# A change to a kernel

A Trainium2 kernel in raw Bass. Each change is traced through the code before it is run; then its result is given, and at the end why.

## The inputs

From the reference program:

~~~python
D_MODEL = 1024
BATCH = 1
SEQ = 256
DEPTH = 1
DEC_BATCH = 8
DEC_SEQ = 4
PAST_LEN = 2048
PAGE_SIZE = 128
D_MIX = D_MODEL
S5_WIDTH = D_MIX // 4
S5_GROUP = 16
S5_GROUPS = S5_WIDTH // S5_GROUP
S5_STATE = 64
RG_WIDTH = D_MIX // 4
RG_BLOCKS = 8
RG_BLOCK = RG_WIDTH // RG_BLOCKS
RG_CONV = 4
RG_C = 8.0
ML_WIDTH = D_MIX // 2
ML_HEADS = 4
ML_DK = ML_WIDTH // ML_HEADS
ML_DV = ML_WIDTH // ML_HEADS
ML_CHUNK = 64
N_EXPERTS = 32
TOP_K = 4
D_FF = D_MODEL
SWIGLU_LIMIT = 7.0
SWIGLU_ALPHA = 1.702
MOE_BLOCK = 128
EPS = 1e-5
IN_SIZES = (S5_WIDTH, RG_WIDTH, RG_WIDTH, ML_WIDTH, ML_WIDTH, ML_WIDTH, ML_WIDTH, ML_HEADS, ML_HEADS)
N_IN = sum(IN_SIZES)
IN_SPLITS = tuple(int(s) for s in np.cumsum(IN_SIZES)[:-1])
kernel_name = "hybrid_s5_rglru_mlstm_moe_step"
F32 = jnp.float32
~~~

The reference program's inputs, by name, type and shape:

~~~text
x_prompt: float32 [1, 256, 1024]
x_sample: float32 [8, 4, 1024]
state_s5_re: float32 [1, 8, 16, 64]
state_s5_im: float32 [1, 8, 16, 64]
state_rg_h: float32 [1, 8, 256]
state_rg_conv: float32 [1, 8, 3, 256]
state_ml_c: float32 [1, 8, 4, 128, 128]
state_ml_n: float32 [1, 8, 4, 128]
state_ml_m: float32 [1, 8, 4]
norm1_g: float32 [1, 1024]
w_in: float32 [1, 1024, 2824]
s5_lambda_re: float32 [1, 16, 64]
s5_lambda_im: float32 [1, 16, 64]
s5_log_step: float32 [1, 16]
s5_b_re: float32 [1, 16, 64, 16]
s5_b_im: float32 [1, 16, 64, 16]
s5_c_re: float32 [1, 16, 16, 64]
s5_c_im: float32 [1, 16, 16, 64]
s5_d: float32 [1, 256]
s5_glu_w: float32 [1, 256, 256]
s5_glu_b: float32 [1, 256]
rg_conv_w: float32 [1, 4, 256]
rg_conv_b: float32 [1, 256]
rg_wa: float32 [1, 8, 32, 32]
rg_ba: float32 [1, 256]
rg_wx: float32 [1, 8, 32, 32]
rg_bx: float32 [1, 256]
rg_lambda: float32 [1, 256]
ml_gate_bias: float32 [1, 8]
ml_norm_g: float32 [1, 512]
w_out: float32 [1, 1024, 1024]
norm2_g: float32 [1, 1024]
router_w: float32 [1, 1024, 32]
router_b: float32 [1, 32]
exp_w1: float32 [1, 32, 1024, 2048]
exp_b1: float32 [1, 32, 2048]
exp_w2: float32 [1, 32, 1024, 1024]
exp_b2: float32 [1, 32, 1024]
final_norm_g: float32 [1024]
~~~

## The kernel

This version passes the check below. Parts that the changes do not touch are left out, as marked.

~~~python
from contextlib import ExitStack
import math
import concourse.bass as bass
from concourse import mybir
ALU = mybir.AluOpType
ACT = mybir.ActivationFunctionType
AX = mybir.AxisListType
F32 = mybir.dt.float32
BF16 = mybir.dt.bfloat16
I32 = mybir.dt.int32
U32 = mybir.dt.uint32
D = 1024
KD = D // 128
TP, NB, NT = 256, 8, 4
TS = NB * NT
T = TP + TS
TILES = [(0, 128), (128, 128), (256, 32)]
# ... lines 18 to 21 left out
NE, TOPK, FF = 32, 4, 1024
NPAIR = NE // 2
# ... lines 24 to 27 left out
CH = 4096
# ... lines 29 to 37 left out
FILLS, _fills_of = {}, [0] * 8
# ... lines 39 to 41 left out
        FILLS[name] = (b, _fills_of[b])
# ... lines 43 to 56 left out
_place(["nT", "wo2", "wo10", "h2T0", "h2T1", "h2T4", "h2T5", "wo11", "lg", "cum02", "h2T2", "h2T3", "lg1", "cum1"],
# ... lines 58 to 94 left out
def build_program(nc, a, o):
    ctx = ExitStack()
    with ctx:
        def sb(name, shape, dt=F32):
            return ctx.enter_context(nc.sbuf_tensor(name, shape, dt))
# ... lines 100 to 108 left out
        iota_e = sb("iota_e", [128, NE])
# ... lines 110 to 114 left out
        psum = ctx.enter_context(nc.psum_tensor("psum", [128, 8, 512], F32))
        def carve(base, shape):
            region, at = base
            n = math.prod(shape[1:])
            v = region[0:shape[0], at:at + n]
            if len(shape) == 3:
                v = v.rearrange("p (x y) -> p x y", x=shape[1])
            if len(shape) == 4:
                v = v.rearrange("p (x y z) -> p x y z", x=shape[1], y=shape[2])
            base[1] += n
            assert base[1] <= region.shape[1], (shape, base[1])
            return v
        mx = ExitStack()
        def ms(name, shape, dt=F32):
            return mx.enter_context(nc.sbuf_tensor(name, shape, dt))
# ... lines 130 to 137 left out
        rb = [rgb[:], 0]
        xc, rr, ri, rt, gate = (carve(rb, [128, 2, T]) for _ in range(5))
        hT = ms("hT", [128, KD, T])
# ... lines 141 to 168 left out
        v_tok, v2 = carve(ra, [128, 2, H, 129]), carve(ra, [128, 129])
        E, E2 = carve(ra, [128, H, 384]), carve(ra, [128, TS])
        qm = carve(ra, [128, H, NB * (TS + NT)])
        assert ra[1] <= CH
        ra[1] = CH
        kw, k2 = carve(ra, [128, 2, H, 128]), carve(ra, [128, 128])
        stS, smpS, scS = carve(ra, [128, H, 384]), carve(ra, [128, TS]), carve(ra, [128, H, TS])
        rb = [ring_a[:], 6 * CH + 2 * H * NB - NB * 129]
        assert H * NB + 4 * CH + ra[1] <= rb[1]
        vw = carve(rb, [128, NB, 129])
        rb = [ra[0], H * 129 * 3]
        pt1, pt2 = carve(rb, [128, J5, 128]), carve(rb, [128, J5, 128])
        b_in = carve(rb, [128, 2, J5, C5])
        b_t = carve(rb, [128, 2, J5, C5])
        BB = carve(rb, [128, 2 * J5, 2, C5])
        c_in = carve(rb, [128, 4, P5])
        CBk = carve(rb, [128, 4, 2 * P5])
        vrow, srow, prow = carve(rb, [128, 128]), carve(rb, [128, 128]), carve(rb, [128, 128])
        nuS = qkT[:, 0:9 * 129].rearrange("p (i v) -> p i v", v=129)
        rb = [ring_a[:], 0]
        c0 = carve(rb, [128, H * NB, 129]).rearrange("p (h b) v -> p h b v", h=H)
        rb = [ring[:, 3, :], 0]
        w_ir, s_first_two = carve(rb, [128, 2, 2, T]), carve(rb, [128, 2, 2, T])
        wB, wax = carve(rb, [128, 4, 128]), carve(rb, [128, 2, 2, 128])
        decay_1, xpS, wgate = carve(rb, [128, T]), carve(rb, [128, 2, NB, 3 + NT]), carve(rb, [128, KD, 32])
        gate_parts, part_sums = t_dve[:], sm[:, 18, :]
        rb = [x1[:].rearrange("p i n -> p (i n)"), 0]
        o_tok, o2 = carve(rb, [128, 2, 512]), carve(rb, [128, 128])
        bias_in = carve(rb, [128, 768])
        bias_parts = carve(rb, [128, 3 * 384]).bitcast(BF16).rearrange("p (w n) -> p w n", w=3)
        rb[1] = 9 * 128
        products = carve(rb, [128, 2, T])
        squares = products[:, 0, 0:128]
        rb[1] = 9 * 128 + 768
        decays = [t_dve[:], decay_1] + [carve(rb, [128, T]) for _ in range(4)]
        rb = [xn[:].rearrange("p i n -> p (i n)"), 0]
        cP = carve(rb, [128, H, 129])
        rb[1] = 0
        s_next_two = carve(rb, [128, 2, 2, T])
        rb[1] = 3 * D - (T + 10 * 128)
        assert rb[1] >= 2 * 2 * T
        s_of = lambda j: (s_first_two if j % 4 < 2 else s_next_two)[:, j % 2]
        rows, rtok, stage = carve(rb, [128, T]), carve(rb, [128, 3, 128]), carve(rb, [128, 7, 128])
        mx.close()
        ring_b = sb("ring_b", [128, 2, CH])
# ... lines 214 to 220 stand in the diff
        g2b, gfb = sb("g2b", [128, D]), sb("gfb", [128, D])
        lg = sb("lg", [128, 3, NE])
        top = sb("top", [128, 3, 8])
        topi = sb("topi", [128, 3, 8], U32)
        topf = sb("topf", [128, 3, 8])
        gk = sb("gk", [128, 3, 8])
        gts = sb("gts", [128, 3, NE])
        mskb = sb("mskb", [128, 3, NE], BF16)
        slot = sb("slot", [128, NPAIR + 1, 3, 2])
        sgate = sb("sgate", [128, NPAIR + 1, 3, 2])
        selb = sb("selb", [128, 2, SLOTS], BF16)
        xg = sb("xg", [128, KD, 2, 128])
        aT = sb("aT", [128, 8, 128])
        sgt = sb("sgt", [128, T])
        S = sb("S", [128, 2, 3, 2, SLOTS])
# ... lines 236 to 241 stand in the diff
        g2_halves, row_halves = halves_of(g2b[:]), [halves_of(xn[:, i, :]) for i in range(3)]
        parts0 = (g2_halves[0], row_halves[2][0], row_halves[0][1])
        parts1 = (g2_halves[1], row_halves[2][1], row_halves[0][0])
        parted = yb[:].bitcast(BF16).rearrange("p x (y n) -> p (x y) n", y=2)
        aT_bf = aT[:].rearrange("p c n -> p (c n)").bitcast(BF16)
        second2 = aT_bf[:, 0:D]
        S_first = aT_bf[:, D:D + 2 * 3 * 2 * SLOTS].rearrange("p (u i x s) -> p u i x s", u=2, i=3, x=2)
        def half_of(v, h):
            return v[:, 512 * h:512 * h + 512]
        def by_chunk(v):
            return v.rearrange("p (k j s) -> p k s j", k=2, s=2)
        def chunks(part):
            return part.rearrange("p (k s j) -> p k s j", k=2, s=2)
        Sb = S[:].rearrange("p u i x s -> p (u i x s)").bitcast(BF16)[:, 0:2 * 3 * 2 * SLOTS].rearrange(
            "p (u i x s) -> p u i x s", u=2, i=3, x=2)
        sems = {}
        def sem(name):
            if name not in sems:
                sems[name] = ctx.enter_context(nc.semaphore(name))
            return sems[name]
# ... lines 262 to 270 left out
            assert counted[line] == VALUES[name][counted[name] - 1], (line, name)
            return sem(line)
        filled = [sem(f"filled{b}") for b in range(8)]
        drained = [sem(f"drained{b}") for b in range(8)]
        def bank(name):
            return psum[:, FILLS[name][0], :]
        def await_fill(eng, name):
            eng.wait_ge(filled[FILLS[name][0]], FILLS[name][1] + 1)
        def await_bank(pe, name):
            if FILLS[name][1]:
                pe.wait_ge(drained[FILLS[name][0]], FILLS[name][1])
        def ends_fill(ins, name):
            ins.then_inc(filled[FILLS[name][0]], 1)
        def vec(name, k=None):
            r, n = VEC[name]
# ... lines 286 to 291 stand in the diff
            return ring[:, s, 0:KD * n].rearrange("p (k n) -> p k n", k=KD)
        WCH = [(U0, 512), (GR0, 512), (1024, 512), (1536, 512), (2048, 512), (2560, 256)]
        W1_STEPS, STEPS = KD, 12
        DEPTH = 8
        UNITS = [(0, 0), (1, 0), (0, 1), (1, 1), (2, None)]
        END_UNITS = [(0, 0), (0, 1), (1, 0), (1, 1), (2, None)]
        ADDED = (2, 4, 8)
        ADDS = 8
        SPARE = 4
        def step_slot(il, opening=False):
            s = il if opening and il < SPARE else (il - 1) % DEPTH
            return s, (ring[:, s, :] if s < 6 else ring_b[:, s - 6, :])
        def slot_filled(il, opening=False):
            s = step_slot(il, opening)[0]
            return sem(f"step_loaded{s}"), 16 if opening and il < SPARE else 16 * ((il - 1) // DEPTH) + 16
# ... lines 307 to 310 left out
        def load_vector(eng, name, src):
            r, n = VEC[name]
            eng.dma_start(vrow[r:r + n, :], src).then_inc(sem("vec_loaded"), 16)
        @block.sync
        def _(sp):
            def load_step(pair, il, narrow=False, end=False, opening=False):
                which = il % STEPS
                s, place = step_slot(il, opening)
                w1, x, kk = which < W1_STEPS, which % 2, which // 2
                if narrow:
                    place = place.rearrange("p (x n) -> p x n", x=2)
                    if w1:
                        src = a["exp_w1"][0][bass.ds(pair * 2, 2), 256 * kk:256 * kk + 256, :].rearrange("x (p s) n -> p x s n", s=2)[:, :, x]
                    else:
                        f0 = 512 * (kk - W1_STEPS // 2)
                        src = a["exp_w2"][0][bass.ds(pair * 2, 2), f0:f0 + 512, :].rearrange("x (p q s) n -> p x q (s n)", q=2, s=2)[:, :, x]
                elif w1:
                    src = a["exp_w1"][0][bass.ds(pair * 2 + x, 1), 256 * kk:256 * kk + 256, :].rearrange("x (p s) n -> p (x s n)", s=2)
                else:
                    f0 = 512 * (kk - W1_STEPS // 2)
                    src = a["exp_w2"][0][bass.ds(pair * 2 + x, 1), f0:f0 + 512, :].rearrange("x (p s) n -> p (x s n)", s=4)
                if end:
                    sp.dma_start(place[:, :, 0:1024], src[:, :, 0:1024]).then_inc(slot_filled(il)[0], 16)
                    sp.dma_start(place[:, :, 1024:2048], src[:, :, 1024:2048]).then_inc(sem("end_filled"), 16)
                else:
# ... lines 336 to 344 stand in the diff
            for i in range(2):
                sp.dma_start(xn[:, i, :], a["x_prompt"][0, 128 * i:128 * i + 128, :]).then_inc(sem(f"x_loaded{i}"), 16)
            sp.dma_start(xn[0:TS, 2, :], a["x_sample"].rearrange("b t n -> (b t) n")).then_inc(sem("x_loaded2"), 16)
            for name, src in VECTORS[4:]:
                load_vector(sp, name, src)
            for c in range(6):
                if c == 1:
                    for x, name in enumerate(("s5_b_re", "s5_b_im")):
                        for gg in range(2):
                            sp.dma_start(b_in[64 * gg:64 * gg + 64, x], a[name][0].rearrange("(j g) p c -> g p j c", g=2)[gg]).then_inc(sem("b_loaded"), 16)
                    for x, name in enumerate(("s5_c_re", "s5_c_im")):
                        for tt in range(2):
                            sp.dma_start(c_in[:, 2 * x + tt, :], a[name][0, 8 * tt:8 * tt + 8].rearrange("g c p -> (g c) p")).then_inc(sem("c_loaded"), 16)
                    for x, name in enumerate(("state_s5_re", "state_s5_im")):
# ... lines 359 to 389 left out
            load_step(0, 7, narrow=True, opening=True)
# ... lines 391 to 394 left out
            load_step(0, 1, narrow=True, opening=True)
# ... lines 396 to 400 left out
            sp.wait_ge(*at("y3_ready", H + 1))
            load_step(0, 8, narrow=True, opening=True)
            sp.wait_ge(*at("c_prompt", 2))
            sp.wait_ge(*at("c0_used", 1))
            sp.wait_ge(*at("vw_ready", 8))
            load_step(0, 5, narrow=True, opening=True)
            sp.wait_ge(sem("m_stored"), 32)
            sp.dma_start(g2b[:], spread(a["norm2_g"][0:1, :], 0, 128)).then_inc(sem("router_loaded"), 16)
            sp.dma_start(rw[:], a["router_w"][0].rearrange("(k p) e -> p k e", p=128)).then_inc(sem("router_loaded"), 16)
            sp.dma_start(rbias[:], spread(a["router_b"][0:1, :], 0, 128)).then_inc(sem("router_loaded"), 16)
            for h in range(H):
                b, f = FILLS[f"cu{h}2"]
                sp.wait_ge(filled[b], f + 1)
            load_step(0, 6, narrow=True, opening=True)
# ... lines 415 to 434 stand in the diff
                    sp.wait_ge(sem("step_done"), done + (il + 1 - DEPTH))
                    load_step(q * 2 + il // STEPS, il, narrow=(first and il < STEPS) or (last and il >= STEPS),
                              end=(last and il == 2 * STEPS - 1))
            with sp.Fori(1, NPAIR // 2 - 1) as q:
                load_pairs(q, q * (2 * STEPS))
            load_pairs(NPAIR // 2 - 1, (NPAIR // 2 - 1) * (2 * STEPS), last=True)
            sp.dma_start(gfb[:], spread(a["final_norm_g"].rearrange("(a n) -> a n", a=1), 0, 128)).then_inc(sem("gf_loaded"), 16)
            def store_rows(n):
                for i in range(2):
                    sp.wait_ge(sem("y_final"), n + i + 1)
                    sp.dma_start(o[0][0, 128 * i:128 * i + 128, :], y_out[:, i, :]).then_inc(sem("stored"), 16)
                sp.wait_ge(sem("y_final"), n + 3)
                sp.dma_start(o[1].rearrange("b t n -> (b t) n"), y_out[0:TS, 2, :]).then_inc(sem("stored"), 16)
            store_rows(0)
            with sp.If(most > SLOTS):
                with sp.Fori(1, SWEEPS) as r:
                    with sp.If(most > r * SLOTS):
# ... lines 452 to 454 left out
                        load_pairs(NPAIR // 2 - 1, r * (NPAIR * STEPS) + (NPAIR // 2 - 1) * (2 * STEPS), last=True)
# ... lines 456 to 459 left out
        def _(pool):
# ... lines 461 to 505 left out
            po(g.iota(iota_e[:], pattern=[[1, NE]], base=0, channel_multiplier=0, allow_small_or_imprecise_dtypes=True))
# ... lines 507 to 565 left out
        def _(act):
# ... lines 567 to 571 left out
            for name, src in VECTORS[:4]:
                load_vector(act, name, src)
# ... lines 574 to 695 left out
            act.sem_inc(drained[FILLS["rows"][0]], 1)
# ... lines 697 to 726 left out
            for i in range(2):
# ... lines 728 to 732 left out
                act.sem_inc(drained[FILLS[f"kt{i}"][0]], 1)
# ... lines 734 to 754 left out
            act.sem_inc(drained[FILLS["rgT"][0]], 1)
# ... lines 756 to 762 left out
            act.sem_inc(drained[FILLS["s5T"][0]], 1)
# ... lines 764 to 790 left out
            for x in range(2):
                src = stage[:, 5 + x, :]
                act.dma_start(o[2 + x][0, 0].rearrange("(j g) p -> j (g p)", g=2), src[0:J5, :]).then_inc(sem("stored"), 16)
                act.dma_start(o[9 + x][0].rearrange("b (j g) p -> (b j) (g p)", g=2), src[J5:9 * J5, :]).then_inc(sem("stored"), 16)
# ... lines 795 to 797 left out
            act.sem_inc(drained[FILLS["nT"][0]], 1)
            act.dma_start(o[14][0].rearrange("b h k -> (b h) k"), stage[0:32, 0, :]).then_inc(sem("stored"), 16)
            act.dma_start(o[7][0, 0], stage[32:36, 0, :]).then_inc(sem("stored"), 16)
            def mean_square(m, i):
                n = TILES[i][1]
                act.wait_ge(*at("x1_added", m + 1))
                A(gfb[0:n, :], x1[0:n, i, :], ACT.Square, accum_out=st2[0:n, i:i + 1]).then_inc(says_now("ms2_ready"), 1)
# ... lines 805 to 824 left out
            A(gk[:, :, 0:TOPK], gk[:, :, 0:TOPK], ACT.Exp).then_inc(says_now("top_exp"), 1)
            def gathered_first():
                for x in range(2):
                    act.wait_ge(sem("gather_ready"), x + 1)
                    A(xg[:, 2 * x:2 * x + 2], psum[:, 6 - 2 * x:8 - 2 * x, 0:256].rearrange("p k (u n) -> p k u n", u=2),
                      ACT.Copy).then_inc(sem("xg_copied"), 1)
            def gathered(t, part):
                for x in (0, 1) if part is None else (part,):
                    act.wait_ge(sem("gather_ready"), t * 4 + x + 1)
                    A(xg[:, 2 * x:2 * x + 2], psum[:, 6 + x % 2, :].rearrange("p (k u n) -> p k u n", k=2, u=2),
                      ACT.Copy).then_inc(sem("xg_copied"), 1)
            def pair_steps(gp, t, onward):
                def sigmoid(x):
                    act.wait_ge(sem("g_clipped"), gp * 2 + 1 + x)
                    A(sg1[:, x, :], gact[:, x, :], ACT.Sigmoid, scale=1.702).then_inc(sem("sig_ready"), 1)
                def turned(x):
                    act.wait_ge(sem("aT_ready"), gp * 2 + 1 + x)
                    A(aT[:, 4 * x:4 * x + 4, :], psum[:, x, :].rearrange("p (k n) -> p k n", k=4), ACT.Copy).then_inc(sem("aT_copied"), 1)
                def gates_turned():
                    act.wait_ge(sem("sgt_ready"), gp + 1)
                    A(sgt[:], psum[:, 2 if onward else 6, 0:T], ACT.Copy).then_inc(sem("sgt_copied"), 1)
# ... lines 846 to 860 left out
                A(yb[:, 0, :], psum[:, 4, :], ACT.Copy).then_inc(sem("y_copied"), 1)
                act.wait_ge(sem("step_done"), gp * STEPS + STEPS)
                A(yb[:, 1, :], psum[:, 5, :], ACT.Copy).then_inc(sem("y_copied"), 1)
            def two_pairs(t, last=False):
                pair_steps(t * 2, t, False)
                pair_steps(t * 2 + 1, t, not last)
            def part_of(dst, rows_):
                A(chunks(dst), by_chunk(rows_), ACT.Copy).then_inc(sem("part_made"), 1)
            def moved(dst, src):
                A(dst, src, ACT.Copy).then_inc(sem("part_made"), 1)
            def split_right():
                row0, row1, row2 = half_of(xn[:, 0, :], 1), half_of(xn[:, 1, :], 1), half_of(xn[0:TS, 2, :], 1)
                part_of(half_of(parts0[0], 1), row0)
                part_of(half_of(parts1[0], 1), row1)
                part_of(half_of(part2[0:TS, :], 1), row2)
# ... lines 876 to 880 left out
                part_of(half_of(second2[0:TS, :], 1), row2)
# ... lines 882 to 886 left out
                part_of(half_of(part2[2 * TS:3 * TS, :], 1), row2)
                act.wait_ge(sem("part_made"), 6)
                moved(half_of(part2[TS:2 * TS, :], 1), half_of(second2[0:TS, :], 1))
            def split_left():
                row0, row1, row2 = half_of(xn[:, 0, :], 0), half_of(xn[:, 1, :], 0), half_of(xn[0:TS, 2, :], 0)
                part_of(half_of(part2[0:TS, :], 0), row2)
                part_of(half_of(parts0[0], 0), row0)
                part_of(half_of(parts1[0], 0), row1)
                act.wait_ge(sem("rest_made"), 7)
                part_of(half_of(second2[0:TS, :], 0), row2)
                act.wait_ge(sem("rest_made"), 10)
                part_of(half_of(part2[2 * TS:3 * TS, :], 0), row2)
                act.wait_ge(sem("part_made"), 15)
                moved(half_of(part2[TS:2 * TS, :], 0), half_of(second2[0:TS, :], 0))
            def split_last():
                row0, row1 = half_of(xn[:, 0, :], 0), half_of(xn[:, 1, :], 0)
                act.wait_ge(sem("rest_made"), 8)
                part_of(half_of(parts0[1], 0), row0)
                act.wait_ge(sem("rest_made"), 9)
                part_of(half_of(parts1[1], 0), row1)
                moved(half_of(parts0[1], 1), parted[:, 0, :])
                moved(half_of(parts1[1], 1), parted[:, 1, :])
            def split_third():
                row0, row1 = half_of(xn[:, 0, :], 0), half_of(xn[:, 1, :], 0)
                act.wait_ge(sem("rest_made"), 11)
                part_of(half_of(parts0[2], 0), row0)
                moved(half_of(parts0[2], 1), parted[:, 2, :])
                act.wait_ge(sem("rest_made"), 12)
                act.wait_ge(sem("part_made"), 21)
                part_of(half_of(parts1[2], 0), row1)
                moved(half_of(parts1[2], 1), parted[:, 3, :])
                act.wait_ge(sem("part_made"), 24)
                act.sem_inc(sem("rows_split"), 1)
            def sweep(t0, opening=False):
                if opening:
# ... lines 922 to 934 left out
                two_pairs(t0 + (NPAIR // 2 - 1), last=True)
            act.wait_ge(*at("count_ready", 1))
            most = act.value_load(cnt[0:1, 0:1], min_val=0, max_val=T)
            def last_norm(n):
                A(st2[:, 14:15], st2[:, 12:13], ACT.Sqrt).then_inc(sem("table_reloaded"), 1)
                for i, (t0, rows_) in enumerate(TILES):
# ... lines 941 to 944 left out
                    A(psum[0:rows_, 4:6, :].rearrange("p b n -> p (b n)"), x1[0:rows_, i, :], ACT.Square,
# ... lines 946 to 949 left out
            sweep(0, opening=True)
# ... lines 951 to 957 left out
        def _(dve):
# ... lines 959 to 1102 left out
            log1p(g_log, g_exp, psum[:, 7, 0:14], g_t1, g_t2)
# ... lines 1104 to 1153 left out
            def s5_scan(j):
# ... lines 1155 to 1160 left out
                bu = psum[:, k:k + 2, 0:T]
# ... lines 1162 to 1174 left out
                dve.sem_inc(drained[k + 1], 1)
# ... lines 1176 to 1273 left out
            def weighted_half(i, c):
                n, cols = TILES[i][1], slice(512 * c, 512 * c + 512)
# ... lines 1276 to 1280 left out
                TT(xn[0:n, i, cols], x1[0:n, i, cols], g2b[0:n, cols], ALU.mult).then_inc(says_now("x2_ready"), 1)
# ... lines 1282 to 1288 left out
            chosen = chosen_.rearrange("p (i k e) -> p i k e", i=3, k=TOPK)
            weighted = yb[:].rearrange("p x n -> p (x n)")[:, 0:3 * TOPK * NE].rearrange("p (i k e) -> p i k e", i=3, k=TOPK)
            by_choice = lambda v, i: spread(v[:, i, 0:TOPK].unsqueeze(3), 3, NE)
            experts = lambda n: spread(spread(iota_e[:].unsqueeze(1).unsqueeze(1), 1, n), 2, TOPK)
# ... lines 1293 to 1317 left out
            src = lambda v: v.rearrange("p (q x) -> p q x", x=2)
            def slots(i, name):
                n = TILES[i][1]
                return TT(pairs(slot, i, n), src(bank(name)[0:n, NE * i:NE * i + NE] if i != 1 else bank(name)[:, 0:NE]), src(mskb[0:n, i, :]), ALU.mult)
            def added_half(i, c):
# ... lines 1323 to 1326 left out
                if c == 1:
                    dve.sem_inc(says_now("x1_added"), 1)
# ... lines 1329 to 1336 left out
            dve.sem_inc(says_now("x1_added"), 1)
# ... lines 1338 to 1344 left out
            dv(logits(0, bank("lg")[:, 0:NE]))
            drains(logits(2, bank("lg")[0:TS, 2 * NE:3 * NE]), "lg")
# ... lines 1347 to 1357 left out
            await_fill(dve, "lg1")
            drains(logits(1, bank("lg1")[:, 0:NE]), "lg1")
            best(1)
            says(choose(slice(1, 2), 1), "mask_ready", 2)
            says(TT(gk[:, :, 0:TOPK], top[:, :, 0:TOPK], spread(top[:, :, 0:1], 2, TOPK), ALU.subtract), "top_diff", 1)
            await_fill(dve, "cum1")
            dv(slots(1, "cum1"))
            drains(V.tensor_reduce(st2[:, 8:9], bank("cum1")[:, NE:2 * NE], AX.X, ALU.max), "cum1")
# ... lines 1366 to 1369 left out
            def add_combined(g0, banks, units=UNITS):
                for c, (i, nn) in enumerate(units):
                    dve.wait_ge(sem("combine_ready"), g0 * len(UNITS) + c + 1)
                    n = TILES[i][1]
                    if i < 2:
                        dst = x1[0:n, i, 512 * nn:512 * nn + 512]
                        TT(dst, dst, psum[0:n, banks[c], :], ALU.add).then_inc(sem("combine_added"), 1)
                    else:
                        for w in range(4):
                            dst = x1[0:n, i, 256 * w:256 * w + 256]
                            TT(dst, dst, psum[n * w:n * w + n, banks[c], 0:256], ALU.add).then_inc(sem("combine_added"), 1)
# ... lines 1381 to 1385 left out
            def split_rests():
                TT(S_first.rearrange("p u i x s -> p (u i) x s"),
                   spread(slot[:, 0:2, :, :].rearrange("p a i x -> p (a i) x").unsqueeze(3), 3, SLOTS), slots4, ALU.is_equal).then_inc(sem("s_again"), 1)
                row0, row1, row2 = half_of(xn[:, 0, :], 1), half_of(xn[:, 1, :], 1), half_of(xn[0:TS, 2, :], 1)
                dve.wait_ge(sem("part_made"), 1)
                rest_of(row0, half_of(parts0[0], 1))
                dve.wait_ge(sem("part_made"), 2)
                rest_of(row1, half_of(parts1[0], 1))
                dve.wait_ge(sem("part_made"), 3)
                rest_of(row2, half_of(part2[0:TS, :], 1))
# ... lines 1396 to 1400 left out
                rest_of(row2, half_of(second2[0:TS, :], 1))
                row0, row1, row2 = half_of(xn[:, 0, :], 0), half_of(xn[:, 1, :], 0), half_of(xn[0:TS, 2, :], 0)
                dve.wait_ge(sem("part_made"), 11)
                rest_of(row2, half_of(part2[0:TS, :], 0))
                dve.wait_ge(sem("part_made"), 12)
                rest_of(row0, half_of(parts0[0], 0))
                dve.wait_ge(sem("part_made"), 13)
                rest_of(row1, half_of(parts1[0], 0))
                dve.wait_ge(sem("part_made"), 14)
                rest_of(row2, half_of(second2[0:TS, :], 0))
                dve.wait_ge(sem("part_made"), 17)
                rest_of(row0, half_of(parts0[1], 0))
                dve.wait_ge(sem("part_made"), 18)
                rest_of(row1, half_of(parts1[1], 0))
            def pair_steps(q, gp, t, u, first=False, onward=False, last=False, opening=False):
# ... lines 1416 to 1423 left out
                TT(SG[:], S[:, u] if opening else Sb[:, u], wide(sgate, p), ALU.mult).then_inc(sem("sg_ready"), 1)
                if opening and u == 0:
# ... lines 1426 to 1432 left out
                for x in range(2):
                    dve.wait_ge(sem("w1_done"), gp * 3 + 2 * x + 1)
                    TSC(gact[:, x, :], psum[:, x, :], 7.0, None, ALU.min).then_inc(sem("g_clipped"), 1)
                    if x == 0:
                        dve.wait_ge(sem("w1_done"), gp * 3 + 2)
                    else:
                        dve.wait_ge(sem("step_done"), gp * STEPS + W1_STEPS)
                    dl(TSC(uact[:, x, :], psum[:, 2 + x, :], 7.0, -7.0, ALU.min, ALU.max))
                    dve.wait_ge(sem("g_clipped"), gp * 2 + 1 + x)
                    dl(STT(out=uact[:, x, :], in0=uact[:, x, :], scalar=1.0, in1=gact[:, x, :], op0=ALU.add, op1=ALU.mult))
                    dve.wait_ge(sem("sig_ready"), gp * 2 + 1 + x)
                    TT(gact[:, x, :], uact[:, x, :], sg1[:, x, :], ALU.mult).then_inc(sem("act_ready"), 1)
                if not last:
# ... lines 1446 to 1448 left out
            def two_pairs(q, t, first=False, last=False, opening=False):
                pair_steps(q, t * 2, t, 0, first=first, opening=opening)
                pair_steps(q, t * 2 + 1, t, 1, onward=not last, last=last, opening=opening)
            def sweep(t0, opening=False):
                two_pairs(0, t0, first=True, opening=opening)
                with dve.Fori(1, NPAIR // 2 - 1) as q:
                    two_pairs(q, t0 + q)
                two_pairs(NPAIR // 2 - 1, t0 + (NPAIR // 2 - 1), last=True)
                add_combined(t0 * 2 + (NPAIR - 1), END_BANKS, END_UNITS)
                dve.wait_ge(sem("combine_added"), (t0 * 2 + NPAIR) * ADDS)
                V.tensor_copy(st2[0:1, 13:14], x1[0:1, 0, 0:1]).then_inc(sem("swept"), 1)
            says(V.tensor_copy(cnt[:], st2[:, 8:9]), "count_ready", 1)
            dve.wait_ge(*at("top_exp", 1))
            dv(V.tensor_reduce(gk[:, :, 4:5], gk[:, :, 0:TOPK], AX.X, ALU.add))
# ... lines 1463 to 1469 stand in the diff
            for w in (1, 2):
                dv(V.tensor_copy(slot[TS * w:TS * w + TS, 0:NPAIR, 2, :], slot[0:TS, 0:NPAIR, 2, :]))
            dve.wait_ge(sem("s_ready"), 1)
            most = dve.value_load(cnt[0:1, 0:1], min_val=0, max_val=T)
            def last_rows(n):
                dve.wait_ge(sem("gf_loaded"), 16)
                for i, (t0, rows_) in enumerate(TILES):
                    dve.wait_ge(sem("root3_ready"), n + i + 1)
                    dv(V.reciprocal(st2[0:rows_, 4 + i:5 + i], st2[0:rows_, 4 + i:5 + i]))
                    STT(out=y_out[0:rows_, i, :], in0=x1[0:rows_, i, :], scalar=st2[0:rows_, 4 + i:5 + i], in1=gfb[0:rows_, :],
                        op0=ALU.mult, op1=ALU.mult).then_inc(sem("y_final"), 1)
            sweep(0, opening=True)
            last_rows(0)
            with dve.If(most > SLOTS):
# ... lines 1484 to 1493 left out
                dve.sem_inc(sem("sums_done"), 1)
                last_rows(3)
        @block.tensor
        def _(pe):
# ... lines 1498 to 1517 left out
            pe.sem_inc(says_now("xn_used"), 1)
# ... lines 1519 to 1521 left out
            def channels(name, c, col, between=None):
                await_bank(pe, name)
                w = slot_view(c % 3, WCH[c][1])
                for k in range(KD):
                    m = M(bank(name)[:, 0:T], w[:, k, col:col + 128], hT[:, k, :], start=(k == 0), stop=(k == KD - 1))
                    if k == KD - 1:
# ... lines 1528 to 1530 left out
            def tokens(name, c, col, i):
# ... lines 1532 to 1534 left out
                for k in range(KD):
                    m = M(bank(name)[:, 0:256], hT[:, k, t0:t0 + n], w[:, k, col:col + 256], start=(k == 0), stop=(k == KD - 1))
                ends_fill(m, name)
            def sample_tokens(name, halves):
                await_bank(pe, name)
                for k in range(KD):
                    for h in range(H):
                        c, col = halves[h // 2]
                        w = slot_view(c % 3, WCH[c][1])
                        m = M(bank(name)[TS * h:TS * h + TS, 0:128], hT[:, k, TP:T], w[:, k, col + 128 * (h % 2):col + 128 * (h % 2) + 128],
                              start=(k == 0), stop=(k == KD - 1))
                ends_fill(m, name)
            def used(name, count):
                b, f = FILLS[name]
                pe.wait_ge(filled[b], f + 1)
                pe.sem_inc(says_now("w_in_used"), 1)
# ... lines 1551 to 1557 left out
            def s5_out(q):
# ... lines 1559 to 1567 left out
                if q % 2 == 1:
                    pe.wait_ge(*at("s5_used", q + 1))
                    pe.sem_inc(filled[FILLS[f"ys{tt}"][0]], 1)
            def gate_products():
                await_bank(pe, "gp")
                for k in range(KD):
# ... lines 1574 to 1643 left out
            pe.sem_inc(says_now("cb_used"), 1)
# ... lines 1645 to 1648 left out
            def row_steps(k):
# ... lines 1650 to 1655 left out
                else:
                    for h in (2 * k - 12, 2 * k - 11):
                        m = M(rb_[:, 320 + TS * h:320 + TS * h + TS], sel4[:, h, :], gsm[0:H, 6, 0:TS], start=True, stop=True)
                    if k == KD - 1:
# ... lines 1660 to 1772 left out
            pe.sem_inc(says_now("c0_used"), 1)
# ... lines 1774 to 1795 left out
            def output(i, c, k, first=False, last=False):
# ... lines 1797 to 1800 left out
                m = M(bank(name)[0:n, :], mixT[:, k, t0:t0 + n], slot_view(3 - c, 512)[:, k, :], start=first, stop=last)
                if last:
# ... lines 1803 to 1812 left out
            pe.sem_inc(says_now("y_turned"), 1)
# ... lines 1814 to 1826 left out
            for m, (c, k) in enumerate([(c, k) for c in range(2) for k in range(2, KD)] + [(c, k) for c in range(2) for k in range(2)]):
# ... lines 1828 to 1834 left out
                output(0, c, k, first=(k == 2), last=(k == 1))
# ... lines 1836 to 1842 left out
            for k in range(KD):
                for c in range(4):
                    m = M(bank("wo2")[TS * c:TS * c + TS, 0:256], mixT[:, k, TP:T],
                          slot_view(3 - c // 2, 512)[:, k, 256 * (c % 2):256 * (c % 2) + 256], start=(k == 0), stop=(k == KD - 1))
# ... lines 1847 to 1856 left out
            def logits(i, hf):
                t0, n = TILES[i]
                b, f = FILLS[f"h2T{2 * i + hf}"]
                out = bank("lg1")[:, 0:NE] if i == 1 else bank("lg")[0:n, NE * i:NE * i + NE]
                pe.wait_ge(drained[b], f + 1)
                for k in range(4 * hf, 4 * hf + 4):
                    m = M(out, h2T[:, k, t0:t0 + n], rw[:, k, :], start=(k == 0), stop=(k == KD - 1))
                return m
            for k in range(KD):
                output(1, 0, k, first=(k == 0), last=(k == KD - 1))
            pe.wait_ge(filled[FILLS["wo10"][0]], FILLS["wo10"][1] + 1)
            pe.sem_inc(says_now("w_out_used"), 1)
# ... lines 1869 to 1871 left out
            for k in range(KD):
                output(1, 1, k, first=(k == 0), last=(k == KD - 1))
# ... lines 1874 to 1880 left out
                if k == 6:
                    pe.wait_ge(*at("mask_ready", 1))
                    await_bank(pe, "cum02")
                    M(cum[:, 0:NE], upper[:], mskb[:, 0, :], start=True, stop=True)
                    M(cum[0:TS, 2 * NE:3 * NE], ones_bf[:, 0:TS], mskb[:, 0, :], start=True, stop=False)
                    ends_fill(M(cum[0:TS, 2 * NE:3 * NE], upper[0:TS, 0:TS], mskb[0:TS, 2, :], start=False, stop=True), "cum02")
            pe.wait_ge(filled[FILLS["wo11"][0]], FILLS["wo11"][1] + 1)
            pe.sem_inc(says_now("w_out_used"), 1)
            turn_rows(1, (0,))
            def bias(bk, col):
                cols = bsplit[0:96].rearrange("p (q n) -> p q n", q=4)
                cols = cols[:, col // 512, 0:512] if col < 2 * FF else cols[:, (col - 2 * FF) // 256:(col - 2 * FF) // 256 + 2, 512:768]
                return M(psum[:, bk, :], selb[0:96].rearrange("p x s -> p (x s)"), cols, start=True, stop=False)
            def gather_first(c, tiles):
                for i in tiles:
                    n = TILES[i][1]
                    m = M(psum[:, (6, 7, 4, 5)[c], 0:256], xn[0:n, i, 256 * (c // 2) + c % 2:256 * (c // 2) + 256:2],
# ... lines 1898 to 1903 left out
            await_bank(pe, "lg1")
            logits(1, 0)
            ends_fill(logits(1, 1), "lg1")
# ... lines 1907 to 1911 left out
            M(cum[:, 0:NE], ones_bf[:], mskb[:, 0, :], start=True, stop=False)
            M(cum[:, 0:NE], ones_bf[0:TS, :], mskb[0:TS, 2, :], start=False, stop=False)
            M(cum[:, 0:NE], upper[:], mskb[:, 1, :], start=False, stop=True)
            for i, (t0, n) in enumerate(TILES):
                m = M(cum[:, NE:2 * NE], ones_bf[0:n, :], mskb[0:n, i, :], start=(i == 0), stop=(i == 2))
# ... lines 1917 to 1919 left out
            for bk in (0, 2, 3):
                bias(bk, 512 * bk)
# ... lines 1922 to 1927 left out
            def gather(part, halves=(0, 1)):
                pe.wait_ge(sem("rows_split"), 1)
                pieces = [(part_, 128, 0) for part_ in parts0] + [(part_, 128, 1) for part_ in parts1] + [(part2[:], 3 * TS, 2)]
                for c in range(4 * part + 2 * halves[0], 4 * part + 2 * halves[-1] + 2):
                    for x, (rows_, n, i) in enumerate(pieces):
                        m = M(psum[:, 6 + c // 2 % 2, 256 * (c % 2):256 * (c % 2) + 256], rows_[0:n, 128 * c:128 * c + 128],
# ... lines 1934 to 1936 left out
            def gather_opening(half):
                pe.wait_ge(sem("s_again"), 1)
                pe.wait_ge(sem("part_made"), 10)
                pieces = ((half_of(parts0[0], 1), 128, 0), (parted[:, 0, :], 128, 0), (parted[:, 2, :], 128, 0),
                          (half_of(parts1[0], 1), 128, 1), (parted[:, 1, :], 128, 1), (parted[:, 3, :], 128, 1),
                          (half_of(part2[:], 1), 3 * TS, 2))
                for c in (2 * half, 2 * half + 1):
                    for x, (rows_, n, i) in enumerate(pieces):
                        m = M(psum[:, 6 + half, 256 * (c % 2):256 * (c % 2) + 256], rows_[0:n, 128 * c:128 * c + 128],
                              S_first[0:n, :, i].rearrange("p u x s -> p u (x s)"), start=(x == 0), stop=(x == len(pieces) - 1))
                m.then_inc(sem("gather_ready"), 1)
            def combine(c, bk, units=UNITS):
                i, nn = units[c]
                t0, n = TILES[i]
                if i < 2:
                    m = M(psum[0:n, bk, :], sgt[:, t0:t0 + n], yb[:, nn, :], start=True, stop=True)
                else:
                    for w in range(4):
                        m = M(psum[n * w:n * w + n, bk, 0:256], sgt[:, t0:t0 + n], yb[:, w // 2, 256 * (w % 2):256 * (w % 2) + 256],
                              start=True, stop=True)
                m.then_inc(sem("combine_ready"), 1)
            def pair_steps(gp, t, u, first=False, onward=False, last=False, opening=False):
                narrow = last or (first and u == 0)
                in_spare = opening and u == 0
                def await_step(w):
                    il = STEPS * u + w
                    filled_slot, value = slot_filled(il, in_spare)
                    pe.wait_ge(filled_slot, t * 48 + value)
                    return step_slot(il, in_spare)[1]
                def both(w):
                    if narrow:
                        place = await_step(w)
                        return [place[:, 2048 * x:2048 * x + 2048] for x in range(2)]
                    if w % 2 == 0:
                        await_step(w)
                        await_step(w + 1)
                    il = STEPS * u + w - w % 2
                    return [step_slot(il + x)[1][:, 2048 * (w % 2):2048 * (w % 2) + 2048] for x in range(2)]
                def step_ends(m, w):
                    if narrow:
                        m.then_inc(sem("step_done"), 1)
# ... lines 1978 to 2009 stand in the diff
                            m.then_inc(sem("w1_done"), 1)
                def w2_step(j):
                    w = both(W1_STEPS + j)
                    ending = last and j == 3
                    for s, nn in ((0, 0), (0, 1), (1, 0), (1, 1)) if j < 3 or ending else ((0, 0), (1, 0), (0, 1), (1, 1)):
                        if ending and (s, nn) == (1, 0):
                            pe.wait_ge(sem("end_filled"), t * 2 + (16 - 2 * (NPAIR // 2 - 1)))
                        for x in range(2):
                            m = M(psum[64 * x:64 * x + 64, 4 + nn, :], aT[:, 2 * j + s, 64 * x:64 * x + 64],
                                  w[x][:, 1024 * s + 512 * nn:1024 * s + 512 * nn + 512], start=False, stop=(j == 3 and s == 1))
                        if j == 3 and (s, nn) == (1, 0):
                            m.then_inc(sem("y0_done"), 1)
                    step_ends(m, W1_STEPS + j)
                def turn_activations(x):
                    pe.wait_ge(sem("act_ready"), gp * 2 + 1 + x)
                    for c in range(4):
                        m = TR(psum[:, x, 128 * c:128 * c + 128], gact[:, x, c:512:4], ident[:])
                    m.then_inc(sem("aT_ready"), 1)
                def turn_gates(bk):
                    pe.wait_ge(sem("sg_ready"), gp + 1)
                    for i, (t0, n) in enumerate(TILES):
                        m = TR(psum[:, bk, t0:t0 + n], SG[0:n, i].rearrange("p x s -> p (x s)"), ident[0:n, 0:n])
                    m.then_inc(sem("sgt_ready"), 1)
                combining = not (first and u == 0)
                if not opening:
                    pe.wait_ge(sem("selb_ready"), gp + 1)
                    for bk in range(4):
# ... lines 2037 to 2044 stand in the diff
                    if combining and k < 3:
                        for c in (2 * k, 2 * k + 1) if k < 2 else (4,):
                            if c < 2:
                                pe.wait_ge(sem("y_copied"), gp * 2 - 1)
                            else:
                                if c == 2:
                                    pe.wait_ge(sem("y_copied"), gp * 2)
                                pe.wait_ge(sem("combine_added"), (gp - 1) * ADDS + c - 1)
                            combine(c, 6 + c % 2)
                    if not combining and k in ((2, 3) if opening else (1, 3)):
                        pe.wait_ge(sem("xg_copied"), t * 4 + 2)
                        if opening:
                            gather_opening(k - 2)
                        else:
# ... lines 2059 to 2084 left out
            def two_pairs(t, first=False, last=False, opening=False):
                pair_steps(t * 2, t, 0, first=first, opening=opening)
                pair_steps(t * 2 + 1, t, 1, onward=not last, last=last)
            def sweep(t0, opening=False):
                if not opening:
                    pe.wait_ge(sem("s_ready"), t0 + 1)
                    gather(0)
                two_pairs(t0, first=True, opening=opening)
                with pe.Fori(1, NPAIR // 2 - 1) as q:
                    two_pairs(t0 + q)
                two_pairs(t0 + (NPAIR // 2 - 1), last=True)
# ... lines 2096 to 2100 left out
            sweep(0, opening=True)
# ... lines 2102 to 2129 left out
~~~

## The check

Each version is built for the chip and then run in the instruction-level simulator with its race detector on. The run must end, and the outputs must be finite and agree with the reference within bounds. A version can fail by a data race, a semaphore race, a deadlock, NaN or inf, wrong values, a read of memory that it has not written, or a refusal by the build. The simulator fills memory that was never written with NaN and refuses most reads of bytes that still belong to an earlier tile.

## Change 1, to the kernel above

~~~diff
--- before.py
+++ after.py
@@ -214,7 +214,6 @@
         acts = sb("acts", [128, 3 * 1024])
         rb = [acts[:], 0]
         h2T, rw, rbias = carve(rb, [128, KD, T]), carve(rb, [128, KD, NE]), carve(rb, [128, NE])
-        chosen_ = carve(rb, [128, 3 * TOPK * NE])
         y_out = acts[:].rearrange("p (i n) -> p i n", i=3)
         rb = [acts[:], 0]
         gact, sg1, uact = (carve(rb, [128, 2, 512]) for _ in range(3))
@@ -236,6 +235,7 @@
         SG = sb("SG", [128, 3, 2, SLOTS])
         yb = sb("yb", [128, 2, 512])
         part2 = sb("part2", [128, D], BF16)
+        chosen_ = yb[:].rearrange("p x n -> p (x n)")[:, 3 * TOPK * NE:6 * TOPK * NE]
         def halves_of(tile_):
             v = tile_.bitcast(BF16)
             return v[:, 0:D], v[:, D:2 * D]
@@ -286,6 +286,8 @@
             return vecs[:, r:r + n] if k is None else vecs[:, r + k:r + k + 1]
         ctx.enter_context(nc.allow_non_contiguous_dma(reason="a few rows of single values"))
         block = ctx.enter_context(nc.Block())
+        def spare_half(x, up):
+            return gfb[:] if x and up else acts[:, 1024 * (x + 2 * up):1024 * (x + 2 * up) + 1024]
         def w_in_cols(c0_, n):
             return a["w_in"][0][:, c0_:c0_ + n].rearrange("(k p) n -> p k n", p=128)
         def slot_view(s, n):
@@ -336,9 +338,9 @@
                     sp.dma_start(place, src).then_inc(slot_filled(il, opening)[0], 16)
             def load_spare():
                 src = a["exp_w1"][0][0:2, 128 * SPARE:128 * SPARE + 256, :].rearrange("x (p s) n -> p x s n", s=2)[:, :, 0]
-                sp.dma_start(acts[:, 0:2048], src[:, 0]).then_inc(sem("spare_loaded"), 16)
-                sp.dma_start(acts[:, 2048:3072], src[:, 1, 0:1024]).then_inc(sem("spare_loaded"), 16)
-                sp.dma_start(gfb[:], src[:, 1, 1024:2048]).then_inc(sem("spare_loaded"), 16)
+                for x in range(2):
+                    for up in range(2):
+                        sp.dma_start(spare_half(x, up), src[:, x, 1024 * up:1024 * up + 1024]).then_inc(sem("spare_loaded"), 16)
             def load_w_out(c):
                 sp.dma_start(slot_view(3 - c, 512), a["w_out"][0][:, c * 512:(c + 1) * 512].rearrange(
                     "(k p) n -> p k n", p=128)).then_inc(sem(f"w_out{c}"), 16)
@@ -415,20 +417,21 @@
             for h in range(H):
                 sp.wait_ge(*at("c_new", h + 1))
                 sp.dma_start(o[13][0, :, h].rearrange("b k v -> k b v"), c0[:, h, :, 0:128]).then_inc(sem("c_stored"), 16)
-            sp.wait_ge(sem("c_stored"), 64)
-            load_step(0, 0, narrow=True, opening=True)
             stored = 16 * 10
             sp.wait_ge(*at("w_out_used", 1))
             load_step(0, 3, narrow=True, opening=True)
+            sp.wait_ge(sem("c_stored"), 64)
+            load_step(0, 0, narrow=True, opening=True)
             sp.wait_ge(*at("w_out_used", 2))
             load_step(0, 2, narrow=True, opening=True)
             sp.wait_ge(*at("ms2_ready", 3))
+            b, f = FILLS["lg1"]
+            sp.wait_ge(drained[b], f + 1)
+            load_spare()
             sp.wait_ge(*at("count_ready", 1))
             most = sp.value_load(cnt[0:1, 0:1], min_val=0, max_val=T)
-            sp.wait_ge(sem("chosen_used"), 1)
-            load_spare()
             for il in range(DEPTH + 1, 2 * STEPS):
-                sp.wait_ge(sem("step_done"), il - DEPTH if il < DEPTH + 1 + SPARE else il + 1 - DEPTH)
+                sp.wait_ge(sem("step_done"), il - DEPTH if il < DEPTH + KD - 1 else il + 1 - DEPTH)
                 load_step(il // STEPS, il, narrow=(il < STEPS))
             def load_pairs(q, done, first=False, last=False):
                 for il in range(2 * STEPS):
@@ -1463,7 +1466,6 @@
             dv(V.reciprocal(gk[:, :, 4:5], gk[:, :, 4:5]))
             dv(TT(gk[:, :, 0:TOPK], gk[:, :, 0:TOPK], spread(gk[:, :, 4:5], 2, TOPK), ALU.mult))
             dv(TT(weighted, chosen, by_choice(gk, slice(0, 3)), ALU.mult))
-            dve.sem_inc(sem("chosen_used"), 1)
             dv(V.tensor_reduce(gts[:], weighted.rearrange("p i k e -> p i e k"), AX.X, ALU.add))
             for i, (t0, n) in enumerate(TILES):
                 dv(V.tensor_copy(pairs(sgate, i, n), src(gts[0:n, i, :])))
@@ -1978,32 +1980,31 @@
                     elif w % 2:
                         m.then_inc(sem("step_done"), 2)
                 def w1_step(k):
-                    if u == 0 and k % 2 == 0:
+                    if u == 0 and (k % 2 == 0 or in_spare and k == SPARE + 1):
                         pe.wait_ge(sem("xg_copied"), t * 4 + k // 2 + 1)
-                    if in_spare and k == SPARE:
-                        pe.wait_ge(sem("spare_loaded"), 48)
-                        w = [acts[:, 0:2048], acts[:, 2048:3072]]
-                    else:
-                        w = both(k)
+                    w = both(k)
                     for bk in (0, 2, 1, 3):
                         for x in range(2):
-                            if in_spare and k == SPARE and x == 1 and bk >= 2:
-                                cols = gfb[:, 512 * bk - 1024:512 * bk - 512]
-                            else:
-                                cols = w[x][:, 512 * bk:512 * bk + 512]
-                            m = M(psum[64 * x:64 * x + 64, bk, :], xg[:, k, u, 64 * x:64 * x + 64], cols, start=False, stop=(k == KD - 1))
+                            m = M(psum[64 * x:64 * x + 64, bk, :], xg[:, k, u, 64 * x:64 * x + 64],
+                                  w[x][:, 512 * bk:512 * bk + 512], start=False, stop=(k == KD - 1))
                         if k == KD - 1 and bk != 3:
                             m.then_inc(sem("w1_done"), 1)
                     step_ends(m, k)
+                def spare_cols(x, bk):
+                    return half_of(spare_half(x, bk // 2), bk % 2)
                 def last_w1_steps():
                     if u == 0:
                         pe.wait_ge(sem("xg_copied"), t * 4 + 4)
-                    w = {k: both(k) for k in (KD - 2, KD - 1)}
+                    ks = (SPARE if in_spare else KD - 2, KD - 1)
+                    if in_spare:
+                        pe.wait_ge(sem("spare_loaded"), 64)
+                    w = {k: both(k) for k in ks if not (in_spare and k == SPARE)}
                     for bk in (0, 2, 1, 3):
-                        for k in (KD - 2, KD - 1):
+                        for k in ks:
                             for x in range(2):
+                                cols = w[k][x][:, 512 * bk:512 * bk + 512] if k in w else spare_cols(x, bk)
                                 m = M(psum[64 * x:64 * x + 64, bk, :], xg[:, k, u, 64 * x:64 * x + 64],
-                                      w[k][x][:, 512 * bk:512 * bk + 512], start=False, stop=(k == KD - 1))
+                                      cols, start=False, stop=(k == KD - 1))
                             if bk == 3:
                                 step_ends(m, k)
                         if bk != 3:
@@ -2037,8 +2038,10 @@
                         if bk == 2 and combining:
                             pe.wait_ge(sem("sgt_copied"), gp)
                         bias(bk, 512 * bk)
-                for k in range(KD if last else KD - 1):
-                    if k == KD - 2 and not last:
+                last_steps = KD - 1
+                w1_order = (0, 1, 2, 3, 5, 6, last_steps) if in_spare else range(KD if last else KD - 1)
+                for k in w1_order:
+                    if (k == last_steps if in_spare else k == KD - 2 and not last):
                         last_w1_steps()
                     else:
                         w1_step(k)
~~~

### Trace

1. The hunks in order:
   - `chosen_` leaves `acts` and becomes yb columns 384 to 767.
   - `spare_half(x, up)` is new and maps onto acts and gfb.
   - `load_spare` issues four DMAs instead of three.
   - The opening load of step 3 moves ahead of the c_stored wait and of step 0.
   - `load_spare` moves ahead of count_ready and waits on the drain of lg1 instead of chosen_used.
   - The refill rule's boundary changes from 13 to 15.
   - The chosen_used increment goes away.
   - `w1_step` loses its spare branch, and `last_w1_steps` takes k = 4 and 7 in the opening pair.
   - The k loop of that pair becomes 0, 1, 2, 3, 5, 6, 7.

2. Extents of chosen_. 3 * TOPK * NE = 384. `weighted` is yb columns 0 to 383 and chosen_ is 384 to 767 of 1024, so `TT(weighted, chosen, ...)` has disjoint operands. Both are fp32 in SBUF and both start on partition 0. acts keeps its size, and yb is defined before chosen_.

3. Does anything write yb columns 384 to 767 while chosen lives? `parted` views yb as four bf16 blocks of 256 fp32 columns each. Blocks 1 and 2 cover 256 to 511 and 512 to 767. The lines of `split_right` that fill parted are left out. The pieces placed there are second and third parts, which follow a rest made by DVE in `split_rests`. Blocks 0 and 1 already overlap weighted, whose last read (the gts reduce) comes after chosen's last read on the same DVE stream. An order that protects weighted therefore covers chosen too. The y_copied copies of ACT come after step_done counts of pair 0. What the closed mx stack held under yb is not printed, so no fault can be rested on it.

4. load_spare now overwrites acts earlier. Who still reads acts? Its old contents are h2T (2304 columns), rw (256) and rbias (32), 2592 in all. The new wait is `sp.wait_ge(drained[b], f + 1)` for lg1. That drain is `drains(logits(1, bank("lg1")[:, 0:NE]), "lg1")` on DVE, after `await_fill(dve, "lg1")`. PE ends that fill with `ends_fill(logits(1, 1), "lg1")`, its last read of h2T and rw; the Trainium skill states that matmuls start and complete in program order. On DVE, logits(0) and logits(2) stand before logits(1), the first under `dv` and the second under `drains`. rbias is thus finished, and chosen no longer lives there.

5. gfb is the target of the fourth load. ACT uses it as junk output in `mean_square`, whose instruction itself increments ms2_ready. The wait for ms2_ready at 3 still stands in front of load_spare, which settles gfb.

6. Can the new wait hang? Everything that lg1 needs from SP (rw, rbias, g2b, w_out and x1 among it) was issued earlier in its program. Nothing that SP issues after load_spare feeds the lg1 drain. count_ready is later on DVE and needs no spare data, so there is no cycle.

7. Contents of the spare. The source rows are 512 to 767 with s = 0, matching step il = 4: x = 0, kk = 2, 256 * 2 = 512. The destinations are:
   - x0 low columns: acts 0 to 1023
   - x1 low: acts 1024 to 2047
   - x0 high: acts 2048 to 3071
   - x1 high: gfb

   Four DMAs give 64, and PE waits for 64, the full total. For bk = 3 and x = 0, `spare_cols` gives the second half of acts 2048 to 3071, which is weight columns 1536 to 2047, as before.

8. gact is acts 0 to 1023, sg1 is 1024 to 2047 and uact is 2048 to 3071. Does the activation work destroy spare weights that PE has yet to read? Banks run 0, 2, 1, 3, with k = 4 then 7 in each.
   - Bank 0 reads acts 0 to 511 and 1024 to 1535. w1_done becomes 1, then DVE writes gact[:, 0] (0 to 511), and ACT, after g_clipped 1, writes sg1[:, 0] (1024 to 1535).
   - Bank 2 reads 2048 to 2559 and gfb. w1_done becomes 2, then uact[:, 0] writes 2048 to 2559.
   - Bank 1 reads 512 to 1023 and 1536 to 2047. w1_done becomes 3, which `gp * 3 + 2 * x + 1` awaits for x = 1, then gact[:, 1] and sg1[:, 1] take those bytes.
   - Bank 3 reads 2560 to 3071. uact[:, 1] waits step_done 8.

   Each overwrite follows exactly its own reader. The increments sit on the final matmul of the bank, so the k = 4 reads are covered.

9. step_done in pair 0: steps 0, 1, 2, 3, 5, 6 give 1 to 6. In bank 3, step 4 gives 7 and step 7 gives 8, since narrow adds 1 each. DVE's W1_STEPS = 8 is met after both.

10. The refills. il 9 to 12 overwrite slots 0 to 3 (steps 0 to 3) at counts 1 to 4. il 13 overwrites slot 4, holding step 5, at count 5; il 14 overwrites slot 5, step 6, at 6. Both are il - 8 and lie below 15. il 15 overwrites slot 6, step 7, and waits 15 + 1 - 8 = 8. il 16 takes slot 7, step 8, at 9. il 23 takes slot 6, holding il 15, at 16. All match the new order. Fill values are unchanged: step 5 awaits 16 on slot 4, and il 13 awaits 32.

11. Steps 3 and 0 swapped. Step 3 goes to ring slot 3, used by w_out chunk 0 and still behind w_out_used 1. Step 0 still follows c_stored 64, which guards the c0 reads. Neither loses a wait that it needs.

12. xg waits. k = 5 now comes first of chunks 4 and 5, and the added condition awaits 5 // 2 + 1 = 3. k = 6 awaits 4, and the final steps await 4. The two opening gathers run in the bodies of k = 2 and k = 3, before k = 5, so those counts can be reached.

13. Accumulation. Bias opens the groups in each bank, and the Trainium skill says later matmuls without first_mm add where bits are set. The order 0, 1, 2, 3, 5, 6, 4, 7 only permutes an fp32 sum, and stop stays on k = 7. For other pairs ks = (6, 7), as before. Loop-body lines after the gather are left out, so an action tied to k = 4 cannot be checked.

14. Weighing: the riskiest new access is the activation writes into acts beside the late spare reads; the bank-by-bank w1_done counts close it. The early overwrite of acts closes by the lg1 drain. No fault follows from the printed lines; the residue is yb's earlier occupant and the hidden body of the k loop. The forecast is a pass.

Verdict before the run: it passes the check (chance of passing: 83 in 100).

### Result

The version passed the check. It also gave the right result on a Trainium2 chip.

## Why change 1 passed

A near version failed with a data race:

~~~text
RaceCondition: Single-core race (core 0)
WRITE(acts) without proper synchronization with prior op READ(acts) which is PE instruction #698, but this WRITE is only synchronized with PE instructions through #697.
Prior Instruction I-4736 :  PE Matmult out=[dt.float32@psum_set+1024:[[4096, 64], [1, 512]]] in=[dt.float32@acts_set+1024:[[3072, 128], [1, 512]], dt.float32@xg_set+1024:[[2048, 128], [1, 64]]] start_tensor_calc=False stop_tensor_calc=False tile_size=(128, 64) tile_position=(0, 0) 
[cut]
~~~

From that version to this one:

~~~diff
--- before.py
+++ after.py
@@ -287,4 +287,6 @@
         ctx.enter_context(nc.allow_non_contiguous_dma(reason="a few rows of single values"))
         block = ctx.enter_context(nc.Block())
+        def spare_half(x, up):
+            return gfb[:] if x and up else acts[:, 1024 * (x + 2 * up):1024 * (x + 2 * up) + 1024]
         def w_in_cols(c0_, n):
             return a["w_in"][0][:, c0_:c0_ + n].rearrange("(k p) n -> p k n", p=128)
@@ -337,7 +339,7 @@
             def load_spare():
                 src = a["exp_w1"][0][0:2, 128 * SPARE:128 * SPARE + 256, :].rearrange("x (p s) n -> p x s n", s=2)[:, :, 0]
-                sp.dma_start(acts[:, 0:2048], src[:, 0]).then_inc(sem("spare_loaded"), 16)
-                sp.dma_start(acts[:, 2048:3072], src[:, 1, 0:1024]).then_inc(sem("spare_loaded"), 16)
-                sp.dma_start(gfb[:], src[:, 1, 1024:2048]).then_inc(sem("spare_loaded"), 16)
+                for x in range(2):
+                    for up in range(2):
+                        sp.dma_start(spare_half(x, up), src[:, x, 1024 * up:1024 * up + 1024]).then_inc(sem("spare_loaded"), 16)
             def load_w_out(c):
                 sp.dma_start(slot_view(3 - c, 512), a["w_out"][0][:, c * 512:(c + 1) * 512].rearrange(
@@ -1990,6 +1992,5 @@
                     step_ends(m, k)
                 def spare_cols(x, bk):
-                    at_ = 2048 * x + 512 * bk
-                    return acts[:, at_:at_ + 512] if at_ < 3072 else gfb[:, at_ - 3072:at_ - 2560]
+                    return half_of(spare_half(x, bk // 2), bk % 2)
                 def last_w1_steps():
                     if u == 0:
@@ -1997,5 +1998,5 @@
                     ks = (SPARE if in_spare else KD - 2, KD - 1)
                     if in_spare:
-                        pe.wait_ge(sem("spare_loaded"), 48)
+                        pe.wait_ge(sem("spare_loaded"), 64)
                     w = {k: both(k) for k in ks if not (in_spare and k == SPARE)}
                     for bk in (0, 2, 1, 3):
~~~

The weakest place is the spare step's new position. PE now reads `acts` and `gfb` for k = 4 inside `last_w1_steps`, bank by bank, while DVE and ACT already write gact, sg1 and uact over the same `acts`.

`spare_half` keeps it right. It puts x0 low at 0 to 1023 (gact), x1 low at 1024 to 2047 (sg1), x0 high at 2048 to 3071 (uact) and x1 high in `gfb`. Each 512-column piece is then overwritten only after the `w1_done` or `step_done` count that follows its own bank's matmuls.

The near version kept x0 whole at 0 to 2047 and x1 low at 2048 to 3071. Its bank 2 matmul for x0 read `acts` from 1024, which is sg1[:, 0]. ACT writes that after g_clipped 1, which follows only the bank 0 count. The message shows such a read: PE #698, input at `acts_set+1024`, output at `psum_set+1024` (bank 2). The WRITE was ordered only through #697. The message does not name the writer; ACT's sigmoid for x = 0 is likely.

The rule comes from the code's counts and the message: a write needs a wait covering the last read of those bytes by another engine.

The trace in hindsight. The forecast was right. Step 8 decided it: "Each overwrite follows exactly its own reader" recounts correctly for banks 0, 2, 1 and 3, and is exactly what the near version broke. Step 7's four destinations and the total of 64 also hold, as do the refill counts in step 10.



Steps 3 and 13 rested on left-out lines: the parted writes, yb's earlier occupant, and the rest of the k loop. The pass found no fault there on the simulated run, and the chip run gave the right result; the hidden lines themselves remain unread.

To carry over. When a buffer's late reads are moved beside writes that reuse it, map each bank's read columns onto the overwriting views and check that each write's wait counts past that bank's last matmul.
